# A change to a kernel

A Trainium2 kernel in Tile. Each change is traced through the code before it is run; then its result is given, and at the end why.

## The inputs

From the reference program:

~~~python
D_MODEL = 1024
BATCH = 1
SEQ = 512
DEPTH = 2
CHUNK = 64
N_A_LAYERS = DEPTH // 2
N_B_LAYERS = DEPTH - N_A_LAYERS
A_HEADS = 8
A_KEY_DIM = 128
A_VAL_DIM = D_MODEL // A_HEADS
A_FORGET_DIM = A_HEADS * A_KEY_DIM
A_IN_DIM = 2 * A_FORGET_DIM + 2 * D_MODEL
B_HEADS = 16
B_HEAD_DIM = D_MODEL // B_HEADS
B_DIM = B_HEADS * B_HEAD_DIM
B_PAST_CHUNKS = 8
B_BAND = (B_PAST_CHUNKS + 1) * CHUNK
REL_CLIP = 256
N_REL = REL_CLIP + CHUNK
FFN_DIM = -(-8 * D_MODEL // (3 * 256)) * 256
NORM_EPS = 1e-6
N_MOD = 6
MASK_VALUE = -1e30
MIN_FORGET = 1e-30
kernel_name = "yoco_hgrn2_chunk_band_attention_trunk"
_drawn_inputs = setup_inputs
def setup_inputs(seed: int = 0) -> dict:
    key = jax.random.key(seed)
    ks = jax.random.split(key, 24)
    f32 = jnp.float32
    nrm = lambda k, shape, s: jax.random.normal(k, shape, f32) * s
    D = D_MODEL
    return {
        "x": nrm(ks[0], (BATCH, SEQ, D), 1.0),
        "c": nrm(ks[1], (BATCH, D), 1.0),
        "mod_w": nrm(ks[2], (DEPTH, D, N_MOD * D), 0.5 * D ** -0.5),
        "mod_b": nrm(ks[3], (DEPTH, N_MOD * D), 0.02),
        "norm_mix": 1.0 + nrm(ks[4], (DEPTH, D), 0.02),
        "norm_ffn": 1.0 + nrm(ks[5], (DEPTH, D), 0.02),
        "ffn_w_in": nrm(ks[6], (DEPTH, D, 2 * FFN_DIM), D ** -0.5),
        "ffn_w_out": nrm(ks[7], (DEPTH, FFN_DIM, D), FFN_DIM ** -0.5),
        "a_w_in": nrm(ks[8], (N_A_LAYERS, D, A_IN_DIM), D ** -0.5),
        "a_w_out": nrm(ks[9], (N_A_LAYERS, D, D), D ** -0.5),
        "a_lb": nrm(ks[10], (N_A_LAYERS, A_FORGET_DIM), 1.0),
        "a_out_norm": 1.0 + nrm(ks[11], (N_A_LAYERS, A_VAL_DIM), 0.02),
        "kv_norm": 1.0 + nrm(ks[12], (D,), 0.02),
        "kv_mod_w": nrm(ks[13], (D, 2 * D), 0.5 * D ** -0.5),
        "kv_mod_b": nrm(ks[14], (2 * D,), 0.02),
        "kv_w": nrm(ks[15], (D, 2 * B_DIM), D ** -0.5),
        "b_w_q": nrm(ks[16], (N_B_LAYERS, D, B_DIM), D ** -0.5),
        "b_w_o": nrm(ks[17], (N_B_LAYERS, B_DIM, D), B_DIM ** -0.5),
        "b_rel_bias": nrm(ks[18], (N_B_LAYERS, N_REL, B_HEADS), 0.5),
        "final_norm": 1.0 + nrm(ks[19], (D,), 0.02),
    }
def setup_inputs(seed=0):
    import zlib
    import numpy as np
    out = dict(_drawn_inputs(seed))
    spreads = {}
    factors = {'norm_mix': 8.0,
     'norm_ffn': 6.835,
     'a_out_norm': 8.0,
     'kv_norm': 8.0,
     'kv_mod_b': 8.0,
     'b_rel_bias': 2.705,
     'final_norm': 2.838}
    for name, (base, spread) in spreads.items():
        noise = np.random.default_rng([zlib.crc32(name.encode()), seed]).standard_normal(out[name].shape)
        drawn = base * np.exp(spread * noise) if base else spread * noise
        out[name] = __import__('jax').numpy.asarray(drawn.astype(out[name].dtype))
    for name, factor in factors.items():
        out[name] = (out[name] * factor).astype(out[name].dtype)
    return out
~~~

## The kernel

This version passes the check below. Parts that the changes do not touch are left out, as marked.

~~~python
from contextlib import ExitStack
import numpy as np
import concourse.bass as bass
import concourse.tile as tile
from concourse import mybir
from concourse._compat import with_exitstack
F32 = mybir.dt.float32
F32R = mybir.dt.float32r
U8 = mybir.dt.uint8
AF = mybir.ActivationFunctionType
ALU = mybir.AluOpType
P = 128
D = 1024
S = 512
KT = D // P
NB = S // P
FF = 2816
FT = FF // P
AH = 8
BH = 16
BD = 64
NREL = 320
EPS = 1e-6
NEG = -1e30
MIN_FORGET = 1e-30
C_C = 0
C_MB = 8
C_KVB = C_MB + 96
C_NM = C_KVB + 16
C_NF = C_NM + 16
C_KVN = C_NF + 16
C_FIN = C_KVN + 8
C_LB = C_FIN + 8
C_ON = C_LB + 8
NCOL = C_ON + 1
FAST = (0, 1)
PLAIN = 4
CUT, WRITE_AT = 256, 11
# ... lines 39 to 44 stand in the diff
GATES = {1: (), 2: (), 3: (0, 1), 4: (2, 3)}
@with_exitstack
def trunk(ctx: ExitStack, tc: tile.TileContext, d, out):
    nc = tc.nc
    T, A, V, G = nc.tensor, nc.scalar, nc.vector, nc.gpsimd
    cst = ctx.enter_context(tc.tile_pool(name="cst", bufs=1))
    wp = ctx.enter_context(tc.tile_pool(name="wp", bufs=3))
    sm = ctx.enter_context(tc.tile_pool(name="sm", bufs=3))
    pp = ctx.enter_context(tc.tile_pool(name="pp", bufs=8, space=bass.MemoryType.PSUM))
    def bank(name):
        return pp.tile([P, S], F32, tag="ps", name=name)
    cols = cst.tile([P, NCOL], F32, tag="cols", name="cols")
    nc.sync.dma_start(cols, d["cols"])
    ident = cst.tile([P, P], F32, tag="ident", name="ident")
    nc.sync.dma_start(ident, d["ident"])
    h = [cst.tile([P, S], F32, tag=f"h{j}", name=f"h{j}") for j in range(KT)]
    ones = cst.tile([P, P], F32, tag="ones", name="ones")
    V.memset(ones, 1.0)
    mean_col = cst.tile([P, 1], F32, tag="mean", name="mean")
    V.memset(mean_col, 1.0 / D)
    V.memset(sm.tile([P, 48], F32, tag="pad", name="pad", bufs=1), 0.0)
    eps = cst.tile([P, 1], F32, tag="eps", name="eps")
    V.memset(eps, EPS)
    nhalf = cst.tile([P, 8], F32, tag="nhalf", name="nhalf")
    V.memset(nhalf, -0.5)
    lb = cst.tile([P, AH], F32, tag="lb", name="lb")
    oml = cst.tile([P, AH], F32, tag="oml", name="oml")
    lbt = sm.tile([P, AH], F32, tag="lbt", name="lbt")
    V.tensor_sub(lbt, cols[:, C_LB:C_LB + AH], cols[:, C_LB:C_LB + AH])
    lbe = sm.tile([P, AH], F32, tag="lbe", name="lbe")
    A.activation(lbe, lbt, AF.Exp)
    lbr = sm.tile([P, AH], F32, tag="lbr", name="lbr")
    V.reciprocal(lbr, lbe)
    lbs = sm.tile([P, AH], F32, tag="lbs", name="lbs")
    V.tensor_mul(lbs, lbe, lbr)
    V.tensor_sub(lb, lbs, lbs)
    V.tensor_scalar(oml, lb, -1.0, 1.0, op0=ALU.mult, op1=ALU.add)
    cact = cst.tile([P, KT], F32, tag="cact", name="cact")
    csig = sm.tile([P, KT], F32, tag="csig", name="csig")
# ... lines 84 to 93 stand in the diff
            A.activation(wl, raw, AF.Copy, scale=-1.0)
            G.dma_start(out=wl, in_=raw, accum_op=ALU.add)
        else:
            low = V.tensor_sub(wl, raw, wh)
            if key[0] in ("av", "g", "zf", "q", "ao") or key[1] == "o":
                state["mods_after"] = low
# ... lines 100 to 106 stand in the diff
    def load(n):
        while state["loaded"] < min(n, len(plan)):
            key, src, nk, n_ = plan[state["loaded"]]
            nm = "_".join(str(x) for x in key)
            raws[key] = wp.tile([P, nk, n_], F32, tag="raw", name=f"r_{nm}")
            nc.sync.dma_start(raws[key], src)
            state["loaded"] += 1
    def fetch(i, ahead):
# ... lines 115 to 121 stand in the diff
            ready[key] = split(raw, nk, n, nm, "w", key)
            if key in shifts:
                sh = shifts[key]
                pa = sm.tile([P, S], F32, tag="et", name=f"wsh_{nm}", bufs=2)[:, 0:P]
                V.tensor_scalar_mul(pa, raw[:, 0, :], sh[:, 0:1])
                for kt in range(1, nk):
                    V.scalar_tensor_tensor(pa, raw[:, kt, :], sh[:, kt:kt + 1], pa, op0=ALU.mult, op1=ALU.add)
                partial[key] = pa
            state["split"] += 1
    def weight(key, ahead=SPLIT_AHEAD):
        assert plan[state["used"]][0] == key, (plan[state["used"]][0], key)
        fetch(state["used"], ahead)
        state["used"] += 1
        return ready.pop(key)
    def take(key):
        assert plan[state["used"]][0] == key, (plan[state["used"]][0], key)
        load(state["used"] + LOAD_AHEAD + 1)
        state["used"] += 1
        state["split"] = state["used"]
        return raws.pop(key)
    def mm3(ps, w, kt, u, start, stop):
        wh, wl = w
        uh, ul = u
        T.matmul(ps, wh[:, kt, :], uh, start=start, stop=False)
        T.matmul(ps, wh[:, kt, :], ul, start=False, stop=False)
        T.matmul(ps, wl[:, kt, :], uh, start=False, stop=stop)
    def proj(key, u, res, kts=range(KT)):
        w = weight(key)
        ps = bank("_".join(str(x) for x in key))
        for kt in range(KT):
            mm3(ps, w, kt, u[kt], kt == 0, kt == KT - 1)
            if kt == KT - 1:
                res.append(ps)
            yield
    def proj_tok(key, u, res):
        pss = [bank("_".join(str(x) for x in key) + f"_{b}") for b in range(NB)]
        for kp in range(KT // 2):
            wh, wl = weight(key + (kp,))
            for k2 in range(2):
                kt = 2 * kp + k2
                uh, ul = u[kt]
                for b in range(NB):
                    c = slice(b * P, (b + 1) * P)
                    T.matmul(pss[b], uh[:, c], wh[:, k2, :], start=kt == 0, stop=False)
                    T.matmul(pss[b], uh[:, c], wl[:, k2, :], start=False, stop=False)
                    T.matmul(pss[b], ul[:, c], wh[:, k2, :], start=False, stop=kt == KT - 1)
                    if kt == KT - 1 and b == NB - 1:
                        res += pss
                    yield
    def usplit(pool, tag, src, nm):
        uh = pool.tile([P, S], F32R, tag=tag + "h", name=nm + "h")
        ul = pool.tile([P, S], F32R, tag=tag + "l", name=nm + "l")
# ... lines 174 to 176 left out
    def square_into(acc, j, nm, c=slice(0, S)):
# ... lines 178 to 186 left out
    def mean_square(acc, nm, b0=0, b1=NB):
# ... lines 188 to 191 left out
    def rstd(pst, nm, b0=0, b1=NB):
# ... lines 193 to 198 left out
    def bcast(rs, nm, b0=0, b1=NB):
        n = b1 - b0
        dg = sm.tile([P, NB, P], F32, tag="ut", name=f"{nm}_dg{b0}", bufs=2)
# ... lines 202 to 206 left out
    def rstd_bcast(pst, nm, b0=0, b1=NB):
        return bcast(rstd(pst, nm, b0, b1), nm, b0, b1)
    def scaled(j, a, nm):
        uh = cst.tile([P, S], F32R, tag=f"uh{j}", name=f"{nm}h{j}", bufs=1)
        ul = cst.tile([P, S], F32R, tag=f"ul{j}", name=f"{nm}l{j}", bufs=1)
        state["scaled"] = A.activation(uh, h[j], AF.Identity, scale=a)
        V.scalar_tensor_tensor(ul, h[j], a, uh, op0=ALU.mult, op1=ALU.subtract)
        return uh, ul
    def early_pair(keys, us, acc, nm):
        ws = [weight(k) for k in keys]
        pss = [bank("e_" + "_".join(str(x) for x in k)) for k in keys]
# ... lines 218 to 234 left out
        for i, ps in enumerate(pss):
            t = sm.tile([P, S], F32, tag="et", name=f"{nm}_z{i}", bufs=2)
# ... lines 237 to 239 left out
    def modulated(pool, tag, j, rb, a, sh, nm):
        t = sm.tile([P, S], F32, tag="ut", name=f"{nm}_t{j}", bufs=2)
        V.scalar_tensor_tensor(t, h[j], a, rb, op0=ALU.mult, op1=ALU.mult)
        uh = pool.tile([P, S], F32R, tag=f"{tag}h{j}", name=f"{nm}h{j}", bufs=1)
        ul = pool.tile([P, S], F32R, tag=f"{tag}l{j}", name=f"{nm}l{j}", bufs=1)
# ... lines 245 to 247 left out
    def mod_vectors(names, extra=None):
        steps = [(vectors.index(v), j) for v in names for j in range(KT)]
        ahead = 2 if extra else 1
        rows, raw = {}, None
# ... lines 252 to 260 left out
        for n, (i, j) in enumerate(steps):
            load_row(n + ahead)
            if j == 0:
                raw = sm.tile([P, KT], F32, tag="mcol", name=f"mcol{i}", bufs=2)
# ... lines 265 to 271 left out
    def drain(gen):
        for _ in gen:
            pass
# ... lines 275 to 278 left out
    def residual(j, ps, g, c=slice(0, S)):
        V.scalar_tensor_tensor(h[j][:, c], ps[:, c], g[:, j:j + 1], h[j][:, c], op0=ALU.mult, op1=ALU.add)
    def fast_inputs(fp, rb, a, sh, nm):
        H = S // 2
        his = [fp.tile([P, 8, H], F32R, tag=f"uo{j}", name=f"{nm}_h{j}") for j in range(KT // 2)]
        los = [[cst.tile([P, 2, H], F32R, tag=f"u{'hl'[q % 2]}{2 * j + q // 2}", name=f"{nm}_l{j}_{q}", bufs=1)
                for q in range(4)] for j in range(KT // 2)]
# ... lines 286 to 288 left out
        sp = sh.rearrange("p (j e) -> p j e", e=2)
# ... lines 290 to 301 left out
        def sums(g, late):
# ... lines 303 to 314 left out
            for j in (2 * g, 2 * g + 1):
                v, u_ = y[:, 2:4, j % 2, :], his[j][:, 6:8, :]
                A.activation(u_, v, AF.Copy)
                V.tensor_sub(los[j][3], v, u_)
        return his, los, sums
    def ffn(layer, z0, u, g2, side, finish):
        nm = f"f{layer}"
        fast = layer in FAST
        with tc.tile_pool(name=nm, bufs=1) as fp:
            a = []
            raw_a = {}
            FIRST = FT - 16
            if fast:
                his, los, sums = fast_inputs(fp, *u, nm)
# ... lines 329 to 332 left out
            def activated(n):
                if not fast or n == FT - 1:
                    return sm.tile([P, S], F32, tag="sq", name=f"{nm}_at{n}", bufs=2)
                g, e = divmod(n, 2) if n < FIRST else divmod(n - FIRST, 4)
                if e == 0:
                    tag, m = (f"ab{g}", 2) if n < FIRST else (f"xs{g}", 4)
                    raw_a[n] = fp.tile([P, m, S], F32, tag=tag, name=f"{nm}_ar{n}")
                return raw_a[n - e][:, e, :]
            def kept(n, at):
                a.append(at if fast else usplit(fp, f"a{n}", at, f"{nm}_a{n}"))
            for n in range(PLAIN if fast else FT):
                sg = sm.tile([P, S], F32, tag="ut", name=f"{nm}_s{n}", bufs=2)
                at = activated(n)
                if n == 0:
                    (tg, bg), (tu, bu) = z0
                    A.activation(sg, tg, AF.Silu, bias=bg)
                    V.scalar_tensor_tensor(at, tu, bu, sg, op0=ALU.add, op1=ALU.mult)
                else:
                    res = []
                    drain(proj((nm, n, 0), u, res))
                    if not fast:
                        next(side, None)
                        next(side, None)
                    elif n in (2, 3):
                        sums(1, n == 3)
                    drain(proj((nm, n, 1), u, res))
                    if not fast:
                        next(side, None)
                    A.activation(sg, res[0], AF.Silu)
                    V.tensor_mul(at, res[1], sg)
                kept(n, at)
                if fast and n in (1, 2):
# ... lines 365 to 370 stand in the diff
            def parts(k):
                if isinstance(a[k], tuple):
                    return a[k]
                if not places:
                    tag, m = room.pop(0)
                    t = fp.tile([P, 2 * m, S], F32R, tag=tag, name=f"{nm}_p{k}")
                    places.extend((t[:, 2 * i, :], t[:, 2 * i + 1, :]) for i in range(m))
                ah, al = places.pop(0)
                A.activation(ah, a[k], AF.Copy)
                V.tensor_sub(al, a[k], ah)
                a[k] = ah, al
                return a[k]
            chunks = ((0, 8), (8, 8), (16, 6))
            if fast:
                pss = [bank(f"{nm}_o{n}_0") for n in range(2)]
                for ci, (k0, nk) in enumerate(chunks):
                    ws = [weight((nm, "o", n, ci)) for n in range(2)]
                    for kt in range(nk):
                        k = k0 + kt
                        if k + 1 < FT:
                            parts(k), parts(k + 1)
                        for w, ps in zip(ws, pss):
                            mm3(ps, w, kt, a[k], k == 0, k == FT - 1)
                    for _ in range(2):
                        next(side, None)
                for n, ps in enumerate(pss):
                    residual(n, ps, g2)
                    later = finish(n, slice(0, S))
            for n in range(2 if fast else 0, KT):
                ws = []
                cuts = (slice(0, S),) if n < KT - 1 or not layer else (slice(0, CUT), slice(CUT, S))
                for c in cuts:
                    ps = bank(f"{nm}_o{n}_{c.start}")
                    for ci, (k0, nk) in enumerate(chunks):
                        if c.start == 0:
                            ws.append(weight((nm, "o", n, ci)))
                        for kt in range(nk):
                            k = k0 + kt
                            if c.start and k in later:
                                later.pop(k)()
                            mm3(ps[:, c], ws[ci], kt, [x[:, c] for x in a[k]], k == 0, k == FT - 1)
                        for _ in range(1 + (fast and ci == 0)):
                            next(side, None)
                    residual(n, ps, g2, c)
                    later = finish(n, c)
            drain(side)
    def fast_tiles(fp, nm, slot, activated, kept, side):
        H = S // 2
        ops = {}
        def halves(key, raw, n_, at=NEAR):
            wh, wl = (wp.tile([P, SHIFT + D], F32R, tag="w" + x, name=f"{key}_{x}")[:, at:at + 4 * n_ * P]
                      .rearrange("p (i j c) -> p i j c", i=n_, j=4) for x in "hl")
# ... lines 423 to 425 left out
        def prepare(n):
            m = f"{nm}_{n}"
            c1 = take((nm, n, "c1")).rearrange("p (o j) c -> p o j c", o=2)
            c2 = take((nm, n, "c2")).rearrange("p (o j) c -> p o j c", o=2)
            x1 = fp.tile([P, 2, 4, P], F32, tag="x1", name=f"{m}_x1")
            x2 = fp.tile([P, 2, 4, P], F32, tag="x2", name=f"{m}_x2")
            b11, b21, b22, b12 = c1[:, 0], c1[:, 1], c2[:, 0], c2[:, 1]
            t2, t1, t3, t4 = x1[:, 0], x1[:, 1], x2[:, 0], x2[:, 1]
# ... lines 434 to 442 left out
            yield
            ops[n, 3], = halves(f"{m}_w4", c2[:, 0:1], 1, NEAR if (n - PLAIN) % EVERY else APART)
            yield
        def stream():
            for n in range(PLAIN, FT):
                yield from prepare(n)
        def product(n, i, ps, s, start, stop):
            wh, wl = ops.pop((n, i))
            for j in range(4):
                uh, ul = slot(j, s)
                f = start and j == 0
                T.matmul(ps, wh[:, j, :], uh, start=f, stop=False, skip_group_check=True)
                T.matmul(ps, wh[:, j, :], ul, start=False, stop=False, skip_group_check=True)
                T.matmul(ps, wl[:, j, :], uh, start=False, stop=stop and j == 3, skip_group_check=True)
        chunks = stream()
        done = {"n": 0}
        def ahead(upto):
            while done["n"] < upto and next(chunks, chunks) is not chunks:
                done["n"] += 1
        AHEAD = 2
        for i, n in enumerate(range(PLAIN, FT)):
            at = activated(n)
            r1, r2, r3 = (bank(f"{nm}_r{q}_{n}")[:, 0:H] for q in (1, 2, 3))
            pu = sm.tile([P, 2, H], F32, tag="ut", name=f"{nm}_pu{n}", bufs=2)
            qu = sm.tile([P, 2, H], F32, tag="et", name=f"{nm}_qu{n}", bufs=2)
            p1, u2, p5, u3 = pu[:, 0, :], pu[:, 1, :], qu[:, 0, :], qu[:, 1, :]
            row1, row2 = at[:, H:S], at[:, 0:H]
            ahead(4 * i + 1 + AHEAD)
            product(n, 1, r1, 1, True, True)
            A.activation(p1, r1, AF.Copy)
            product(n, 5, r2, 4, True, True)
            A.activation(p5, r2, AF.Copy)
            ahead(4 * i + 2 + AHEAD)
            product(n, 6, r1, 5, False, True)
            A.activation(u2, r1, AF.Copy)
            product(n, 2, r3, 3, True, True)
            V.tensor_add(p1, r3, p1)
            A.activation(p1, p1, AF.Silu)
            ahead(4 * i + 3 + AHEAD)
            product(n, 7, r1, 6, False, True)
            A.activation(u3, r1, AF.Copy)
            ahead(4 * i + 4 + AHEAD)
            product(n, 3, r2, 7, False, True)
            V.tensor_add(row2, u3, p5)
            V.tensor_add(row1, r2, u2)
            V.tensor_mul(row1, row1, p1)
            product(n, 4, r1, 2, False, True)
            A.activation(p5, r1, AF.Silu)
            last = V.tensor_mul(row2, row2, p5)
            kept(n, at)
            if i % 3:
                state["mods_after"] = last
# ... lines 495 to 500 stand in the diff
    mix = ctx.enter_context(ExitStack())
    hp = mix.enter_context(tc.tile_pool(name="hgrn", bufs=1))
    up = cst
    acc = sm.tile([P, S], F32, tag="nacc", name="acc0", bufs=1)
    first = [bank(f"first{i}") for i in range(6)]
    fraw, mrow, wfs, u, sqs, a1 = {}, {}, {}, {}, {}, []
    def load_mod(j, v):
        if v and j in (0, 2):
            t = hp.tile([P, 3, D], F32, tag="kq", name=f"mrow{v}_{j}", bufs=2)
            for i, k in enumerate((j, 4 + j, 5 + j)):
                mrow[k, 1] = t[:, i, :]
        elif v and j < 4:
            mrow[j, v] = hp.tile([P, D], F32, tag="f", name=f"mrow{v}_{j}", bufs=2)
        elif not v and j in (4, 5):
            if j == 4:
                t = hp.tile([P, NB, D], F32, tag="vt", name="mrow0_4")
                mrow[4, 0], mrow[5, 0] = t[:, 0, :], t[:, 1, :]
        elif not v:
            pool, tag = ((hp, "mraw2"), (mp, "mraw"))[j in (2, 3)]
            mrow[j, v] = pool.tile([P, D], F32, tag=tag, name=f"mrow{v}_{j}", bufs=2)
# ... lines 521 to 525 left out
    def mod_entry(j, v):
        raw = sm.tile([P, 1], F32, tag=f"m{v}", name=f"m{v}_{j}", bufs=4)
        mw = mrow.pop((j, v))
        V.scalar_tensor_tensor(mw, mw, 1.0, crow, op0=ALU.mult, op1=ALU.mult, accum_out=raw)
        r = sm.tile([P, 1], F32, tag=f"a{v}", name=f"a{v}_{j}", bufs=KT)
        if v:
            A.activation(r, raw, AF.Identity, scale=cols[:, C_NM + j:C_NM + j + 1], bias=gb[:, j:j + 1])
        else:
            A.activation(r, raw, AF.Identity, bias=cols[:, C_MB + j:C_MB + j + 1])
        return r
    def high(j):
        wfs[j] = [wp.tile([P, 6, P], F32R, tag="w" + x, name=f"first{j}_{x}") for x in "hl"]
        A.activation(wfs[j][0], fraw[j], AF.Copy)
    def low(j):
        V.tensor_sub(wfs[j][1], fraw[j], wfs[j][0])
    def square(j):
        if j:
            sqs[j] = sm.tile([P, S], F32, tag="sq", name=f"n0_sq{j}", bufs=2)
        A.activation(sqs[j] if j else acc, h[j], AF.Square)
    def rounded(j):
        u[j] = [up.tile([P, S], F32R, tag=f"u{x}{j}", name=f"u00{x}{j}", bufs=1) for x in "hl"]
        A.activation(u[j][0], h[j], AF.Copy, scale=a1[j])
    def rest(j):
        V.scalar_tensor_tensor(u[j][1], h[j], a1[j], u[j][0], op0=ALU.mult, op1=ALU.subtract)
    def normed(j, a):
        t = sm.tile([P, S], F32, tag="ut", name=f"u0_t{j}", bufs=2)
        V.scalar_tensor_tensor(t, h[j], a, rbs, op0=ALU.mult, op1=ALU.mult)
        return t
    def shifted(j, t, sh, between):
        uh = up.tile([P, S], F32R, tag=f"uh{j}", name=f"u0h{j}", bufs=1)
        ul = up.tile([P, S], F32R, tag=f"ul{j}", name=f"u0l{j}", bufs=1)
        A.activation(uh, t, AF.Identity, bias=sh)
        between()
        V.scalar_tensor_tensor(ul, t, sh, uh, op0=ALU.add, op1=ALU.subtract)
# ... lines 560 to 565 left out
        (wh, wl), (uh, ul) = wfs[0], u[0]
# ... lines 567 to 608 left out
    def core(p, kq, f):
# ... lines 610 to 613 left out
        def totals(hh, t):
            n = S // hh
            t2 = t.rearrange("p (n c) -> p n c", c=2)
# ... lines 617 to 626 left out
        ps = bank(f"fine{p}_0")
# ... lines 628 to 653 left out
        ps = bank(f"l32_{p}")
# ... lines 655 to 669 left out
        ps = bank(f"l64_{p}")
# ... lines 671 to 680 left out
        ps = bank(f"l128_{p}")
# ... lines 682 to 725 left out
            oe = sm.tile([P, NB, P], F32, tag="et", name=f"oe{hd}", bufs=2)
# ... lines 727 to 758 left out
    def value_half(x):
        pss = []
# ... lines 761 to 797 left out
    side = mod_vectors(("g1", "sc2", "sh2", "g2"), hp)
# ... lines 799 to 829 left out
        for _ in range(KEEP):
# ... lines 831 to 928 left out
    mraw = hp.tile([P, len(FINE), 32], F32, tag="mraw", name="mraw")
# ... lines 930 to 933 left out
    on = [ons[i // 2][:, i % 2, :] for i in range(AH)]
# ... lines 935 to 939 left out
        for i, _ in enumerate(core(p, *gate[p])):
# ... lines 941 to 949 left out
        w, ps = weight(("ao", n)), bank(f"ao_{n}")
        part.append((w, ps))
        for kt in range(KT - 2):
# ... lines 953 to 956 left out
    drain(side)
# ... lines 958 to 961 left out
    for n in range(KT):
# ... lines 963 to 966 left out
        else:
            res = []
            drain(proj(("ao", n), y, res))
# ... lines 970 to 983 left out
    def finish(n, c):
        if n == 0:
            V.scalar_tensor_tensor(a_kv, mod["sck"], 1.0, cols[:, C_KVN:C_KVN + KT], op0=ALU.add, op1=ALU.mult)
        square_into(acc, n, "n2")
        us.append(scaled(n, a_kv[:, n:n + 1], "us2"))
    shifts[("k", 0)] = shifts[("k", 1)] = mod["shk"]
    with tc.tile_pool(name="mx", bufs=1) as mx:
# ... lines 991 to 994 left out
    with tc.tile_pool(name="attn", bufs=1) as ap:
# ... lines 996 to 1042 left out
        def bvalue_half(x):
            pss = []
# ... lines 1045 to 1064 left out
        def transposes(hd, i, s):
# ... lines 1066 to 1070 left out
            base = pts[hd][:, i * P:(i + 1) * P]
# ... lines 1072 to 1090 left out
                    t = sm.tile([P, S], F32, tag="et", name=f"oraw{p}", bufs=2)
# ... lines 1092 to 1095 left out
        def osplit(j, src):
            uh = ap.tile([P, S], F32R, tag=f"uqh{j}", name=f"oh{j}", bufs=1)
            ul = ap.tile([P, S], F32R, tag=f"uql{j}", name=f"ol{j}", bufs=1)
# ... lines 1099 to 1119 left out
        side = mod_vectors(("sc2b", "sh2b"))
        LAG, LAG2 = 3, 4
        units = [(hd, i) for hd in range(BH) for i in range(NB)]
        live = {}
        credit = CREDIT
        hold = None
        with tc.issue_after(state["modulated_act"].ins):
            A.activation(csig[:, 0:1], cols[:, 0:1], AF.Exp)
        while have["n"] < 1:
            next(fill)
        for k in range(len(units) + LAG2 + 1):
            if k < len(units):
                hd, i = units[k]
                while have["n"] < hd // 2 + 1:
                    next(fill)
                live[k] = scores(hd, i)
            if 0 <= k - LAG < len(units):
                transposes(*units[k - LAG], live.pop(k - LAG))
            m = k - LAG2 - 1
            if m >= 0 and units[m][0] % 2 and units[m][1] == NB - 1:
                output(units[m][0] // 2)
            if k % 3 == 2:
                next(side, None)
            credit += RATES[0] if k < RATES[1] else RATES[2] if k < RATES[3] else RATES[4]
            while credit >= 1 and (hold is None or k >= 8 * (hold - 1) - 1):
                hold = next(fill, None)
                credit -= 1
        drain(fill)
        drain(side)
        acc = sm.tile([P, S], F32, tag="nacc", name="acc3", bufs=1)
        a_f1 = gain_scale(C_NF + KT, mod["sc2b"], "a_f1")
        shifts[("f1", 0, 0)] = shifts[("f1", 0, 1)] = mod["sh2b"]
        us = []
        for n in range(KT):
            if n < len(part):
                w, ps = part[n]
                for kt in (KT - 2, KT - 1):
                    mm3(ps, w, kt, y[kt], False, kt == KT - 1)
            else:
                res = []
                drain(proj(("bo", n), y, res))
                ps = res[0]
            residual(n, ps, mod["g1b"])
            square_into(acc, n, "n3")
            us.append(scaled(n, a_f1[:, n:n + 1], "us3"))
            if n == 3:
                with tc.issue_after(state["scaled"].ins):
                    A.activation(csig[:, 0:1], cols[:, 0:1], AF.Silu)
        z0, rb = early_pair((("f1", 0, 0), ("f1", 0, 1)), us, acc, "n3")
    if 1 in FAST:
        u = rb, a_f1, mod["sh2b"]
    else:
        u = [modulated(up, "u", j, rb, a_f1[:, j:j + 1], mod["sh2b"][:, j:j + 1], "u3") for j in range(KT)]
# ... lines 1173 to 1190 stand in the diff
            got["rs"] = rstd(mean_square(acc, "n4", 0, CUT // P), "n4", 0, CUT // P)
        def write():
            rb = bcast(got["rs"], "n4", 0, CUT // P)
            per = 4
            for j in range(0, KT, per):
                yo = wp.tile([P, per, CUT], F32, tag="raw", name=f"yo{j}")
                for i in range(per):
                    V.scalar_tensor_tensor(yo[:, i, :], h[j + i][:, c], cols[:, C_FIN + j + i:C_FIN + j + i + 1], rb,
                                           op0=ALU.mult, op1=ALU.mult)
                nc.sync.dma_start(head[:, j:j + per, :], yo)
        return {3: mean, WRITE_AT: write}
    def last_tokens():
        sq = sm.tile([P, S], F32, tag="sq", name="n4_sq_last", bufs=2)
        V.tensor_mul(sq[:, CUT:S], h[KT - 1][:, CUT:S], h[KT - 1][:, CUT:S])
        gained(KT - 1)
        nb, b0 = (S - CUT) // P, CUT // P
        pst = bank("n4_ss_last")
        for i, x in enumerate((acc, sq)):
            for b in range(nb):
                T.matmul(pst[:, nb * i + b:nb * i + b + 1], x[:, (b0 + b) * P:(b0 + b + 1) * P], mean_col, start=True, stop=True)
        pts = [[bank(f"y{b}_{e}") for e in range(2)] for b in range(nb)]
        for j in range(KT):
            for b in range(nb):
                T.transpose(pts[b][j // 4][:, (j % 4) * P:(j % 4 + 1) * P], hw[j][:, b * P:(b + 1) * P], ident)
        m1 = sm.tile([P, NB], F32, tag="ms", name="n4_m1")
        V.tensor_scalar_add(m1[:, 0:nb], pst[:, 0:nb], EPS)
        m2 = sm.tile([P, NB], F32, tag="ms", name="n4_m2")
        V.tensor_add(m2[:, 0:nb], m1[:, 0:nb], pst[:, nb:2 * nb])
        rs = sm.tile([P, NB], F32, tag="rs", name="n4_rs")
        G.tensor_tensor(rs[:, 0:nb], m2[:, 0:nb], nhalf[:, 0:nb], op=ALU.pow)
        for b in range(nb):
            yo = wp.tile([P, D], F32, tag="raw", name=f"yt{b}")
            A.activation(yo[:, 0:S], pts[b][0], AF.Copy, scale=rs[:, b:b + 1])
            V.tensor_scalar_mul(yo[:, S:D], pts[b][1], rs[:, b:b + 1])
            nc.sync.dma_start(tail[b], yo)
    ffn(1, z0, u, mod["g2b"], mod_vectors(("g2b",)), finish)
def weight_plan(d):
    plan = []
    one = lambda key, src, nk=KT: plan.append((key, src, nk, P))
# ... lines 1230 to 1235 stand in the diff
            for v in range(2):
                key = ("c1", "c2")[v] if layer in FAST and n >= PLAIN else v
                one((nm, n, key), d["ffn_in"][layer, n, v])
# ... lines 1239 to 1244 stand in the diff
    for p, hds in ((1, (3,)), (2, (4, 5)), (3, (6, 7))):
        if p == 2:
            tok(("av", 1), d["a_v"][1])
        for hd in GATES[p]:
            one(("g", hd), d["a_g"][hd])
        for hd in hds:
            one(("zf", hd), d["a_zq"][hd - 3, 0])
            one(("q", hd), d["a_zq"][hd - 3, 1])
    for hd in GATES[4] + (4, 5, 6, 7):
        one(("g", hd), d["a_g"][hd])
    for n in range(KT):
        one(("ao", n), d["a_out"][n])
    ffn(0)
    one(("k", 0), d["b_k"][0])
    one(("k", 1), d["b_k"][1])
    tok(("bv", 0), d["b_v"][0])
    for p in range(KT):
        if p >= 2:
            one(("k", p), d["b_k"][p])
        one(("bq", p), d["b_q"][p])
        if p == V1_AFTER:
            tok(("bv", 1), d["b_v"][1])
    for n in range(KT):
        one(("bo", n), d["b_o"][n])
    ffn(1)
    return plan
def _blocks(w, nk=None):
    k, n = w.shape
    return np.ascontiguousarray(w.reshape(k // P, P, n // P, P).transpose(2, 1, 0, 3))
def _halves(w):
    k, n = w.shape
    return np.ascontiguousarray(w.reshape(k // 256, 2, P, n // S, S).transpose(3, 0, 2, 1, 4))
def _cols(v):
    return v.reshape(-1, P).T
def _layout(i):
    a = {k: np.asarray(v) for k, v in i.items()}
    r = {}
    r["xT"] = np.ascontiguousarray(a["x"][0].T)
    order = np.concatenate([np.arange(v * D, (v + 1) * D) for v in (0, 1, 2, 4, 3, 5)])
    r["cols"] = np.ascontiguousarray(np.concatenate([
        _cols(a["c"][0]), _cols(a["mod_b"][0][order]), _cols(a["mod_b"][1]), _cols(a["kv_mod_b"]),
        _cols(a["norm_mix"][0]), _cols(a["norm_mix"][1]), _cols(a["norm_ffn"][0]), _cols(a["norm_ffn"][1]),
        _cols(a["kv_norm"]), _cols(a["final_norm"]), _cols(a["a_lb"][0]), _cols(a["a_out_norm"][0])], axis=1))
    mw = np.concatenate([a["mod_w"][0][:, order], a["mod_w"][1], a["kv_mod_w"]], axis=1)
    r["modw"] = np.ascontiguousarray(mw.T).reshape(14, KT, P, D)
    aw = _blocks(a["a_w_in"][0])
    q, z = aw[0:8], aw[8:16]
    fst = np.stack([z[0], q[0], z[1], q[1], z[2], q[2]])
    r["a_first"] = np.ascontiguousarray(fst.transpose(2, 1, 0, 3))
    r["a_zq"] = np.ascontiguousarray(np.stack([z[3:], q[3:]], axis=1))
    r["a_g"] = aw[24:32]
    r["a_v"] = _halves(a["a_w_in"][0][:, 2 * D:3 * D])
    r["a_out"] = _blocks(a["a_w_out"][0])
    fi = np.stack([_blocks(w).reshape(2, FT, P, KT, P).transpose(1, 0, 2, 3, 4) for w in a["ffn_w_in"]])
    for layer in FAST:
        b = fi[layer, PLAIN:].copy()
# ... lines 1301 to 1307 stand in the diff
    r["b_o"] = _blocks(a["b_w_o"][0])
    idx = np.clip(np.arange(S)[None, :] - np.arange(P)[:, None] - 128, 0, NREL - 1)
    r["rel"] = np.ascontiguousarray(a["b_rel_bias"][0][idx].transpose(2, 0, 1))
    r["ident"] = np.eye(P, dtype=np.float32)
    s, t = np.arange(32)[:, None], np.arange(32)[None, :]
    ms = []
    for hh in FINE:
        if hh == 0:
            m = s == t
        else:
            m = (s // (2 * hh) == t // (2 * hh)) & (s % (2 * hh) < hh) & (t % (2 * hh) >= hh)
        ms.append(np.tile(m, (4, 1)))
    r["masks"] = np.ascontiguousarray(np.stack(ms, axis=1).astype(np.float32))
    return r
def kernel(**inputs):
    import concourse.bacc as _bacc
    import concourse.bass_utils as _bu
    arrays = _layout(inputs)
# ... lines 1326 to 1328 left out
    for name, a in arrays.items():
        a = np.ascontiguousarray(a)
        feed[f"in_{name}"] = a
        d[name] = nc.dram_tensor(f"in_{name}", a.shape, mybir.dt.from_np(a.dtype), kind="ExternalInput").ap()
    out = nc.dram_tensor("out", (D * S,), F32, kind="ExternalOutput").ap()
# ... lines 1334 to 1336 left out
    y = np.asarray(res.results[0]["out"]).reshape(D * S)
    return np.concatenate([y[:D * CUT].reshape(D, CUT).T, y[D * CUT:].reshape(S - CUT, D)], axis=0).reshape(1, S, D)
~~~

## The check

Each version is built for the chip and then run in the instruction-level simulator with its race detector on. The run must end, and the outputs must be finite and agree with the reference within bounds. A version can fail by a data race, a semaphore race, a deadlock, NaN or inf, wrong values, a read of memory that it has not written, or a refusal by the build. The simulator fills memory that was never written with NaN and refuses most reads of bytes that still belong to an earlier tile. Tile gives a tile its slot at its first write; tiles of one tag take their slots in the order in which the code first writes them, while other ready work may be reordered; a deadlock over slots is found when the kernel is built.

## Change 1, to the kernel above

~~~diff
--- before.py
+++ after.py
@@ -39,6 +39,8 @@
 FINE = (0, 1, 2, 4, 8, 16)
 SHIFT = 64
 NEAR, APART, EVERY = 16, 24, 4
+OUT, PAIRS, CHUNK = 1, 6, 5
+HELD = (6, 7)
 V1_AFTER, CREDIT, RATES = 1, 3.0, (3.5, 16, 2.0, 56, 1.5)
 KEEP = 5
 EARLY = (3, 5)
@@ -84,10 +86,18 @@
     A.activation(csig, cols[:, C_C:C_C + KT], AF.Sigmoid)
     V.tensor_mul(cact, cols[:, C_C:C_C + KT], csig)
     def by_transfer(key):
+        if key[0] == f"f{OUT}" and key[1] == "o":
+            return 2 <= key[2] < HELD[0]
         return key[0] in [f"f{layer}" for layer in FAST] and key[1] == PLAIN - 1
     def split(raw, nk, n, nm, tag, key):
-        wh = wp.tile([P, nk, n], F32R, tag=tag + "h", name=f"{nm}_h")
-        wl = wp.tile([P, nk, n], F32R, tag=tag + "l", name=f"{nm}_l")
+        if key in spare:
+            wh, wl = spare.pop(key)()
+        elif key[:2] == (f"f{OUT}", "o") and key[2] in HELD:
+            wh, wl = (wp.tile([P, SHIFT + D], F32R, tag=tag + x, name=f"{nm}_{x}")[:, NEAR:NEAR + nk * n]
+                      .rearrange("p (k c) -> p k c", k=nk) for x in "hl")
+        else:
+            wh = wp.tile([P, nk, n], F32R, tag=tag + "h", name=f"{nm}_h")
+            wl = wp.tile([P, nk, n], F32R, tag=tag + "l", name=f"{nm}_l")
         A.activation(wh, raw, AF.Copy)
         state.pop("meanwhile", lambda: None)()
         if by_transfer(key):
@@ -100,7 +110,7 @@
         return wh, wl
     plan = weight_plan(d)
     ready = {}
-    shifts, partial = {}, {}
+    shifts, partial, spare = {}, {}, {}
     state = {"loaded": 0, "split": 0, "used": 0}
     raws = {}
     LOAD_AHEAD, SPLIT_AHEAD = 2, 1
@@ -115,7 +125,7 @@
         load(i + LOAD_AHEAD + 1)
         if i + ahead + 1 < len(plan) and by_transfer(plan[i + ahead + 1][0]):
             ahead += 1
-        while state["split"] < min(i + ahead + 1, len(plan)) and plan[state["split"]][0][-1] not in ("c1", "c2"):
+        while state["split"] < min(i + ahead + 1, len(plan)) and str(plan[state["split"]][0][-1])[0] != "c":
             key, _, nk, n = plan[state["split"]]
             nm = "_".join(str(x) for x in key)
             raw = raws.pop(key)
@@ -365,6 +375,10 @@
                     sums(0, n == 2)
             if fast:
                 fast_tiles(fp, nm, slot, activated, kept, side)
+            if layer == OUT:
+                drain(side)
+                fast_out(fp, nm, a, raw_a, FIRST, g2, finish)
+                return
             room = [("sp0", 1), ("sp1", 1)] + [(f"uo{j}", 2) for j in range(4)] + [("x1", 1), ("x2", 1)]
             room += [(f"ab{g}", 1) for g in range(FIRST // 2)] + [(f"xs{g}", 2) for g in range(4)]
             places = []
@@ -495,6 +509,174 @@
                 next(side, None)
         state["mods_after"] = last
         fetch(state["used"] - 1, 1)
+    def fast_out(fp, nm, a, raw_a, first, g2, finish):
+        H = S // 2
+        row1, row2 = slice(H, S), slice(0, H)
+        K0 = 2 * PAIRS
+        halves = (slice(0, CUT), slice(CUT, S))
+        room = [(cst, f"ul{i}", 1) for i in range(8)] + [(cst, "uh4", 1), (cst, "uh5", 1)]
+        room = [(fp, f"sp{i}", 1) for i in range(10)] + room + [(fp, "sp10", 1), (cst, "uh6", 1), (cst, "uh7", 1)]
+        room += [(mp, "mraw", 2), (mp, "mraw", 2), (mp, "crow", 2), (fp, "xs0", 4)]
+        room += [(fp, f"ab{g}", 2) for g in range(2)] + [(fp, "xs1", 4)]
+        units = []
+        def unit():
+            if not units:
+                pool, tag, m = room.pop(0)
+                kw = {"bufs": 2} if tag == "mraw" else {"bufs": 1}
+                t = pool.tile([P, m, S], F32R, tag=tag, name=f"{nm}_u{len(room)}", **kw)
+                units.extend(t[:, i, :] for i in range(m))
+            return units.pop(0)
+        def split_plain(k):
+            if not isinstance(a[k], tuple):
+                ah, al = unit(), unit()
+                A.activation(ah, a[k], AF.Copy)
+                V.tensor_sub(al, a[k], ah)
+                a[k] = ah, al
+            return a[k]
+        order = (PAIRS - 1,) + tuple(range(first // 2, PAIRS - 1)) + tuple(range(first // 2))
+        sums_at = dict(zip(order, ("uo0", "uo1", "uo2", "uo3", "xs2", "xs3")))
+        slots = {}
+        def pair(j):
+            k = 2 * j
+            base = k if k < first else first + 4 * ((k - first) // 4)
+            return raw_a[base][:, k - base:k - base + 2, :]
+        def two(x):
+            return x.rearrange("p (a c) -> p a c", a=2)
+        def prepare_pairs():
+            for j in order:
+                r = pair(j)
+                y0 = sm.tile([P, 2, H], F32, tag="et", name=f"{nm}_y{j}", bufs=2)
+                y2 = sm.tile([P, 2, H], F32, tag="ut", name=f"{nm}_z{j}", bufs=2)
+                V.tensor_add(y0[:, 0, :], r[:, 0, row2], r[:, 1, row2])
+                V.tensor_sub(y0[:, 1, :], y0[:, 0, :], r[:, 0, row1])
+                yield
+                V.tensor_sub(y2[:, 0, :], r[:, 0, row1], r[:, 0, row2])
+                V.tensor_sub(y2[:, 1, :], r[:, 1, row1], y0[:, 1, :])
+                yield
+                t = fp.tile([P, 8, H], F32R, tag=sums_at[j], name=f"{nm}_q{j}")
+                for i, y in enumerate((y0, y2)):
+                    A.activation(t[:, 2 * i:2 * i + 2, :], y, AF.Copy)
+                    V.tensor_sub(t[:, 4 + 2 * i:6 + 2 * i, :], y, t[:, 2 * i:2 * i + 2, :])
+                    yield
+                oh, ol, m = two(unit()), two(unit()), two(unit())
+                A.activation(oh, r[:, :, row1], AF.Copy)
+                A.activation(m[:, 0, :], r[:, 1, row2], AF.Copy)
+                V.tensor_sub(ol, r[:, :, row1], oh)
+                V.tensor_sub(m[:, 1, :], r[:, 1, row2], m[:, 0, :])
+                slots[j] = {1: (oh[:, 0, :], ol[:, 0, :]), 3: (oh[:, 1, :], ol[:, 1, :]), 2: (m[:, 0, :], m[:, 1, :])}
+                slots[j].update({4 + i: (t[:, i, :], t[:, 4 + i, :]) for i in range(4)})
+                yield
+        ops = {}
+        def one(i, q, raw):
+            at = APART if q == 7 and i % 2 == 0 else NEAR
+            wh, wl = (wp.tile([P, SHIFT + D], F32R, tag="w" + x, name=f"{nm}_o{i}_{q}{x}")[:, at:at + PAIRS * P]
+                      .rearrange("p (j c) -> p j c", j=PAIRS) for x in "hl")
+            A.activation(wh, raw, AF.Copy)
+            V.tensor_sub(wl, raw, wh)
+            ops[i, q] = wh, wl
+        def weights(i):
+            def got(x):
+                return take((nm, "o", i, x))
+            def temp(n_):
+                return fp.tile([P, PAIRS, P], F32, tag=f"x{n_}", name=f"{nm}_t{n_}_{i}")
+            b11 = got("c11")
+            one(i, 1, b11)
+            yield
+            b12, t1 = got("c12"), temp(1)
+            V.tensor_sub(t1, b12, b11)
+            one(i, 5, t1)
+            yield
+            b22, t2 = got("c22"), temp(2)
+            V.tensor_sub(t2, b22, t1)
+            one(i, 6, t2)
+            yield
+            b21 = got("c21")
+            one(i, 2, b21)
+            t3 = temp(1)
+            V.tensor_sub(t3, b22, b12)
+            t4 = temp(2)
+            V.tensor_sub(t4, b21, t2)
+            yield
+            one(i, 7, t3)
+            yield
+            one(i, 3, b22)
+            yield
+            one(i, 4, t4)
+            yield
+        def stream():
+            for i in range(4):
+                yield from weights(i)
+        chunks = stream()
+        done = {"n": 0}
+        def ahead(upto):
+            while done["n"] < upto and next(chunks, chunks) is not chunks:
+                done["n"] += 1
+        def product(i, q, ps, s, start):
+            wh, wl = ops.pop((i, q))
+            for j in range(PAIRS):
+                uh, ul = slots[j][s]
+                f = start and j == 0
+                T.matmul(ps, wh[:, j, :], uh, start=f, stop=False, skip_group_check=True)
+                T.matmul(ps, wh[:, j, :], ul, start=False, stop=False, skip_group_check=True)
+                T.matmul(ps, wl[:, j, :], uh, start=False, stop=j == PAIRS - 1, skip_group_check=True)
+        def onto(n, c, ps):
+            V.scalar_tensor_tensor(h[n][:, c], ps, g2[:, n:n + 1], h[n][:, c], op0=ALU.mult, op1=ALU.add)
+        prep = prepare_pairs()
+        pss = [bank(f"{nm}_o{n}_0") for n in range(2)]
+        for ci in range(2):
+            ws = [weight((nm, "o", n, ci)) for n in range(2)]
+            for kt in range(CHUNK):
+                k = K0 + CHUNK * ci + kt
+                for k2 in (k, min(k + 1, FT - 1)):
+                    split_plain(k2)
+                for w, ps in zip(ws, pss):
+                    mm3(ps, w, kt, a[k], k == K0, k == FT - 1)
+        for n, ps in enumerate(pss):
+            residual(n, ps, g2)
+        for n in range(2, HELD[0]):
+            ps = bank(f"{nm}_o{n}_0")
+            for ci in range(2):
+                w = weight((nm, "o", n, ci))
+                for kt in range(CHUNK):
+                    k = K0 + CHUNK * ci + kt
+                    mm3(ps, w, kt, a[k], k == K0, k == FT - 1)
+                    if kt != 2:
+                        next(prep, None)
+                    if n == HELD[0] - 1 and ci and kt in (1, 3):
+                        ahead((kt + 1) // 2)
+            residual(n, ps, g2)
+        drain(prep)
+        def beside():
+            t = fp.tile([P, 2, D], F32R, tag="uo0", name=f"{nm}_o6_w")
+            return [t[:, e, NEAR:NEAR + CHUNK * P].rearrange("p (k c) -> p k c", k=CHUNK) for e in range(2)]
+        spare[nm, "o", HELD[0], 1] = beside
+        for i in range(4):
+            n0, n1 = 2 * i, 2 * i + 1
+            r1, r2, r3 = (bank(f"{nm}_or{q}_{i}")[:, 0:H] for q in (1, 2, 3))
+            for at, (q, ps, s, start, n, c) in enumerate((
+                    (1, r1, 1, True, n0, row1), (5, r2, 4, True, n1, row2), (6, r1, 5, False, n1, row1),
+                    (2, r3, 3, True, n0, row1), (7, r1, 6, False, n1, row2), (3, r2, 7, False, n1, row1),
+                    (4, r1, 2, False, n0, row2))):
+                ahead(7 * i + at + 3)
+                product(i, q, ps, s, start)
+                onto(n, c, ps)
+            if n0 not in HELD:
+                finish(n0, slice(0, S))
+                finish(n1, slice(0, S))
+        ws = {n: [weight((nm, "o", n, ci)) for ci in range(2)] for n in HELD[::-1]}
+        later, step = {}, 0
+        for c, ns in zip(halves, (HELD[::-1], HELD)):
+            for n in ns:
+                ps = bank(f"{nm}_o{n}_{c.start}h")
+                for ci in range(2):
+                    for kt in range(CHUNK):
+                        k = K0 + CHUNK * ci + kt
+                        if c.start and step in later:
+                            later.pop(step)()
+                        step += bool(c.start)
+                        mm3(ps[:, c], ws[n][ci], kt, [x[:, c] for x in a[k]], k == K0, k == FT - 1)
+                residual(n, ps, g2, c)
+                later = finish(n, c) or later
     mods = ctx.enter_context(ExitStack())
     mp = mods.enter_context(tc.tile_pool(name="mods", bufs=2))
     crow = mp.tile([P, D], F32, tag="crow", name="crow", bufs=1)
@@ -1173,18 +1355,21 @@
     acc = sm.tile([P, S], F32, tag="nacc", name="acc4", bufs=1)
     head = out[0:D * CUT].rearrange("(j p s) -> p j s", p=P, s=CUT)
     tail = out[D * CUT:D * S].rearrange("(b p d) -> b p d", p=P, d=D)
-    hw = []
+    hw, held = [], {}
     def gained(n):
-        t = cst.tile([P, S], F32, tag=f"uh{n}", name=f"hw{n}", bufs=1)[:, 0:S - CUT]
+        if n % 2 == 0:
+            held["t"] = cst.tile([P, 2, S - CUT], F32, tag=f"uh{n // 2}", name=f"hw{n}", bufs=1)
+        t = held["t"][:, n % 2, :]
         A.activation(t, h[n][:, CUT:S], AF.Copy, scale=cols[:, C_FIN + n:C_FIN + n + 1])
         hw.append(t)
     def finish(n, c):
-        if c.start:
+        if c.start and n == KT - 1:
             last_tokens()
             return None
         square_into(acc, n, "n4", c)
-        if n < KT - 1:
+        if n < KT - 1 and c.stop == S:
             gained(n)
+        if n != HELD[0] or c.stop == S:
             return None
         got = {}
         def mean():
@@ -1230,6 +1415,22 @@
     def tok(key, src):
         for kp in range(KT // 2):
             plan.append((key + (kp,), src[kp], 2, S))
+    def out_plan(nm, layer):
+        def plain(n, ci):
+            k0 = 2 * PAIRS + CHUNK * ci
+            one((nm, "o", n, ci), d["ffn_out"][layer, n, :, k0:k0 + CHUNK, :], CHUNK)
+        for ci in range(2):
+            for n in range(2):
+                plain(n, ci)
+        for n in range(2, HELD[0]):
+            for ci in range(2):
+                plain(n, ci)
+        for i in range(4):
+            for x, c, e in (("c11", 0, 0), ("c12", 1, 0), ("c22", 1, 1), ("c21", 0, 1)):
+                one((nm, "o", i, x), d["ffn_out"][layer, 2 * i + c, :, e * PAIRS:(e + 1) * PAIRS, :], PAIRS)
+        for n in HELD[::-1]:
+            for ci in range(2):
+                plain(n, ci)
     def ffn(layer):
         nm = f"f{layer}"
         for n in range(FT):
@@ -1239,6 +1440,9 @@
         chunks = tuple(enumerate(((0, 8), (8, 8), (16, 6))))
         first = 2 if layer in FAST else 0
         order = [(n, c) for c in chunks for n in range(first)] + [(n, c) for n in range(first, KT) for c in chunks]
+        if layer == OUT:
+            out_plan(nm, layer)
+            return
         for n, (ci, (k0, nk)) in order:
             one((nm, "o", n, ci), d["ffn_out"][layer, n, :, k0:k0 + nk, :], nk)
     tok(("av", 0), d["a_v"][0])
@@ -1301,7 +1505,9 @@
         for v, parts in enumerate((((0, 0), (0, 1)), ((1, 1), (1, 0)))):
             fi[layer, PLAIN:, v] = np.concatenate([b[:, c, :, k::2, :] for c, k in parts], axis=2)
     r["ffn_in"] = np.ascontiguousarray(fi)
-    r["ffn_out"] = np.stack([_blocks(w) for w in a["ffn_w_out"]])
+    fo = np.stack([_blocks(w) for w in a["ffn_w_out"]])
+    fo[OUT] = fo[OUT][:, :, list(range(0, 2 * PAIRS, 2)) + list(range(1, 2 * PAIRS, 2)) + list(range(2 * PAIRS, FT)), :]
+    r["ffn_out"] = fo
     r["b_k"] = _blocks(a["kv_w"][:, :D])
     r["b_v"] = _halves(a["kv_w"][:, D:])
     r["b_q"] = _blocks(a["b_w_q"][0])
~~~

### Trace

1. The diff, hunk by hunk.
   - Constants: `OUT, PAIRS, CHUNK = 1, 6, 5` and `HELD = (6, 7)`.
   - `by_transfer` and `split`: transfer for `f1` outputs 2 to 5, wide `wh`/`wl` tiles for 6 and 7, and a `spare` place for one key.
   - `fetch`: the split loop stops at any key whose last part begins with "c".
   - `ffn`: layer 1 drains `side`, calls `fast_out` and returns.
   - `fast_out`: tags `sp0`..`sp10`, `ul*`, `uh4`..`uh7`, `mraw`, `crow`, `xs*`, `ab*`, `uo*`, `x1`, `x2`, `et`, `ut`, `wh`, `wl`, `raw`, and PSUM tag `ps`.
   - `gained`/`finish`: pairs of `hw` share `uh0`..`uh3`; the halves of outputs 6 and 7 are handled apart.
   - `weight_plan`, `_layout`: new key order, and k tiles reordered for layer 1.

2. Does the plan order equal the use order? The plan gives (0,0),(1,0),(0,1),(1,1), then (n,0),(n,1) for n 2..5, then c11,c12,c22,c21 for i 0..3, then 7 and 6. The use is `for ci in range(2): ws = [weight(...) for n in range(2)]`, then n 2..5. The generator takes "c11","c12","c22","c21", and `HELD[::-1]` comes last. The first `ahead(1)` comes at n=5, ci=1, kt=1, after `weight` took (5,1), so the assertion in `take` holds.

3. Is the algebra right? With A11=`r[:,0,row1]`, A12=`r[:,1,row1]`, A21, A22 in `row2`: `y0` holds S1=A21+A22 and S2=S1-A11, and `y2` holds S3=A11-A21 and S4=A12-S2. Weights: t1=B12-B11, t2=B22-t1, t3=B22-B12, t4=B21-t2.
   - n0 row1 receives M1, then M2.
   - n1 row2 receives M5, then U3=M1+M6+M7.
   - n1 row1 receives M1+M6, then M5+M3.
   - n0 row2 receives U3+M4.

   These are the four Winograd outputs with t4's sign flipped. The `_layout` list puts even k in places 0..5 and odd k in 6..11, matching `e * PAIRS`. Values close.

4. Do the PSUM groups hold? r1 starts at product 1 and gets products 6, 7, 4 with start False; r2 starts at 5 and gets 3; r3 starts at 2. Each r has its own bank. Reading a partial sum between matmuls is allowed on the chip, as the Trainium skill's PSUM page says of a synchronised read, and these matmuls have `skip_group_check=True`. Closed.

5. Does `room` suffice, and is each place free? Plain k 12..21 need 20 units: sp0..sp9, ul0..ul7, uh4, uh5. The pairs need 3 x 6 = 18.
   - j=5 takes sp10, uh6, uh7.
   - j=3 and j=4 take mraw, mraw, crow, six units.
   - j=0 takes three of xs0, whose k 6..9 belong to pairs 3 and 4, done before.
   - j=1 takes the last of xs0 and ab0.
   - j=2 takes ab1 and one of xs1, whose pair 5 and k 12, 13 are done.

   The sums for j=1 and j=2 go to xs2 and xs3, split earlier. `drain(side)` precedes the reuse of `crow`. No unit is taken while its old reader is still to be written.

6. The `wh` slots, three: at `weight((nm,"o",1,1))`, plan[i+2] is (2,1), a transfer key, so (2,1) is split while (0,1),(1,1),(2,0) are held. Does that lock? Its first write waits for the matmuls of (0,1), which need later `split_plain` copies on the scalar engine. Those copies use other tags, and Tile may issue ready work ahead, so no cycle is forced. In the product phase `ahead(7*i+at+3)` holds three operand pairs: at, at+1, at+2. It fits.

7. The `raw` slots: `got("c21")` also requests the next c11 and c12. Those loads wait for c12 (read last by t3) and for c21 or c22. Neither t3 nor the reads of c21 need the new loads. No cycle.

8. The temporaries. `temp` is `fp.tile([P, PAIRS, P], F32, tag=f"x{n_}", ...)`, in the pool opened by `tc.tile_pool(name=nm, bufs=1)`. Tags x1 and x2 thus have one slot each, and no `bufs` is passed here. By hand for i=0:
   - `b12, t1 = got("c12"), temp(1)`: t1 takes the x1 slot; readers are `one(i, 5, t1)` and the subtraction giving t2.
   - `b22, t2 = got("c22"), temp(2)`: t2 takes the x2 slot at `V.tensor_sub(t2, b22, t1)`; one reader is `one(i, 6, t2)`.
   - `t3 = temp(1)`, first written by `V.tensor_sub(t3, b22, b12)`: all readers of t1 are earlier and none is this instruction, so x1 becomes free. Closed for t3.
   - `t4 = temp(2)`, first written by `V.tensor_sub(t4, b21, t2)`. Is x2 free then?

9. Following that question: t4 is a new tile of tag x2, not a second name for t2. Its slot is granted at its first write, which is this subtraction. The only x2 slot belongs to t2 until every accessor of t2 has run, and this subtraction reads t2. The instruction therefore needs a slot that only its own completion can release. Reordering cannot help: no earlier instruction can release t2, as the last reader is the waiting one. The existing code had t2 and t4 as separate halves, `x1[:, 0]` and `x2[:, 1]`, so it never met this. The cycle occurs already at i=0, in the chunk reached by `ahead(4)`.

10. Could an earlier tile supply a second x2 slot? `prepare` in `fast_tiles` uses x2 in the same pool without `bufs`, so the pool's 1 stands. The old `room` entry `("x2", 1)` is past the `return`.

11. The remaining places. `ws` for 7 and 6 holds four weights: three in `wp`, and (6,1) in `beside`, an 8 KiB `uo0` tile whose last product readers precede it. `finish(7, first half)` returns None and `finish(6, first half)` returns mean and write; in the second half step 3 runs mean, step 11 runs write, and `finish(7)` calls `last_tokens` after `gained(6)`. The order of `hw` is 0 to 7. The body of `square_into` is left out, so the accumulation of its halves cannot be checked. Growth in `sp` tags is unsettled because other users of the space are left out.

12. Weighing: step 9 is certain on every schedule and is found while the build allocates slots, before any simulated value. The other suspicions closed or rest on unseen lines. The forecast is a deadlock over tag x2: t4's first write waits for t2's release, and that release waits for the same instruction.

Verdict before the run: it deadlocks (chance of passing: 4 in 100).

### Result

The version deadlocked.

~~~text
DeadlockException: Deadlock detected!
Tile f1_t2_0_12457 (needed by I-12458, InstTensorTensor from kernel.py::598) is waiting for a slot of tag 'x2' of pool 'f1' (bufs=1); all of that tag's slots are held by f1_t2_0_12424.
Tile r_f1_o_1_c22_12547 (needed by I-12548, InstDMACopy from kernel.py::122) is waiting for a slot of tag 'raw' of pool 'wp' (bufs=3); all of that tag's slots are held by r_f1_o_0_c21_12407, r_f1_o_1_c11_12422, r_f1_o_1_c12_12449.
If the tiles on a line above must be live at the same time, raise bufs= for their tag or give some of them another tag.
  line 1540, in kernel: with tile.TileContext(nc) as tc:
~~~

## Trying a fix

Step 9 holds: f1_t2_0_12457 is t4, needed by subtraction I-12458, and f1_t2_0_12424 is t2, holder of the only x2 slot (bufs=1). The c22_1 load waits because raw tile c21_0 is read by that same subtraction. Writing the result over t2 needs no second slot.

~~~diff
--- before.py
+++ after.py
@@ -595,5 +595,5 @@
             t3 = temp(1)
             V.tensor_sub(t3, b22, b12)
-            t4 = temp(2)
+            t4 = t2
             V.tensor_sub(t4, b21, t2)
             yield
~~~

The subtraction now writes the tile it reads, element over element, after both reads in `one(i, 6, t2)`, so x2 needs one slot and c21 is released for the next c22 load. The next t2 waits only for `one(i, 4, t4)`. No space is added and the value of t4 is unchanged. Left are faults the deadlock may have hidden: the reused places, the four held weights with `beside`, and the halves in `finish`, part of which rests on unseen lines. Chance of passing: 80 in 100.

The patched version passed the check.

The run confirms that the patch cures the fault and passes the whole check in the simulator; the patched version was not run on a chip, and no run tested any hunk alone. It gives up separate life for `t2` and `t4`: the overwrite follows both reads in `one(i, 6, t2)`. Another tag for `t4`, or more `bufs=` for `x2`, would also remove the wait, at the price of space. "The next t2 waits only for `one(i, 4, t4)`" is true of its slot alone: its first write also needs `b22` and `t1`.

## Why change 1 failed

A tile gets its slot at its first write, and a slot is released only after every accessor of its holder. A first write that reads the holder of its own one-slot tag therefore waits for itself. In `prepare`, the older code for the input products, `t2` and `t4` are halves of `x1` and `x2`, two tiles under two tags, so a write of `t4` that reads `t2` asks for no slot that `t2` holds.

On a chip. The build stops while the instructions are being ordered, so no program exists and nothing reaches a chip.

The trace in hindsight. Steps 8 and 9 decided it, and both hold.

Step 5 is right in "The sums for j=1 and j=2 go to xs2 and xs3": `order` is (5, 3, 4, 0, 1, 2), so zip gives uo0, uo1, uo2, uo3, xs2, xs3. The unit counts, 20 and 18, recount too.

Step 7 is false in one detail: by `load(state["used"] + LOAD_AHEAD + 1)`, `got("c22")` already requests the next c11, and `got("c21")` adds only the next c12. The message agrees: the tile number of that c11, 12422, comes just before that of `t2`, 12424, and that of c12 is 12449.

Step 7's "No cycle" for `raw` holds taken alone, since the `raw` line was gone once the subtraction could run. The patched version settles the doubts of steps 6 and 11 in the simulator. Step 11 rested on left-out `square_into` lines and other users of the space.

To carry over. Where a new temporary shares a tag with an operand that its first write reads, check whether a slot of that tag can come free without that write, which with one slot it cannot. If not, write into the held tile where its old value is not needed again, use another tag, or raise `bufs=` where space allows.
